# A change to a kernel

A Trainium2 kernel in raw Bass. Each change is traced through the code before it is run; then its result is given, and at the end why.

## The inputs

From the reference program:

~~~python
D_MODEL = 2048
BATCH = 1
SEQ = 256
DEPTH = 1
DEC_BATCH = 8
DEC_SEQ = 4
PAST_LEN = 2048
PAGE_SIZE = 128
CONV_WIDTH = D_MODEL // 2
CONV_K = 3
POOL_WIDTH = D_MODEL // 2
POOL_WINDOWS = (2, 4, 8, 16)
N_POOL_GROUPS = 4
POOL_GROUP = POOL_WIDTH // N_POOL_GROUPS
POOL_STATE = 15
CHUNK = 128
GMLP_WIDTH = D_MODEL // 2
GMLP_HEAD = 128
GMLP_HEADS = GMLP_WIDTH // GMLP_HEAD
N_BRANCH = 3
IN_COLS = 3 * CONV_WIDTH + POOL_WIDTH + 2 * GMLP_WIDTH + N_BRANCH * D_MODEL
N_GROUPS_MOE = 4
EXP_PER_GROUP = 4
N_EXPERTS = N_GROUPS_MOE * EXP_PER_GROUP
TOP_K = 2
D_FF_EXPERT = D_MODEL // 4
EPS = 1e-6
kernel_name = 'hybrid_conv_pool_gmlp_hmoe_step'
_drawn_inputs = setup_inputs
def setup_inputs(seed: int = 0) -> dict:
    key = jax.random.key(seed)
    ks = jax.random.split(key, 32)
    f32 = jnp.float32
    def nrm(k, shape, scale=1.0):
        return jax.random.normal(k, shape, f32) * scale
    D = D_MODEL
    return {
        'x_prompt': nrm(ks[0], (BATCH, SEQ, D)),
        'x_sample': nrm(ks[1], (DEC_BATCH, DEC_SEQ, D)),
        'c_prompt': nrm(ks[2], (BATCH, D)),
        'c_sample': nrm(ks[3], (DEC_BATCH, D)),
        'state_conv': nrm(ks[4], (DEPTH, DEC_BATCH, CONV_K - 1, CONV_WIDTH)),
        'state_pool': nrm(ks[5], (DEPTH, DEC_BATCH, POOL_STATE, POOL_WIDTH)),
        'w_ada': nrm(ks[6], (DEPTH, D, 6 * D), 0.2 * D ** -0.5),
        'b_ada': nrm(ks[7], (DEPTH, 6 * D), 0.01),
        'g_norm1': 1.0 + nrm(ks[8], (DEPTH, D), 0.05),
        'w_in': nrm(ks[9], (DEPTH, D, IN_COLS), D ** -0.5),
        'conv_w': nrm(ks[10], (DEPTH, CONV_K, CONV_WIDTH), CONV_K ** -0.5),
        'pool_w': nrm(ks[11], (DEPTH, N_POOL_GROUPS, POOL_GROUP, POOL_GROUP), POOL_GROUP ** -0.5),
        'pool_scale': 1.0 + nrm(ks[12], (DEPTH, POOL_WIDTH), 0.1),
        'g_v': 1.0 + nrm(ks[13], (DEPTH, GMLP_WIDTH), 0.05),
        'w_s': nrm(ks[14], (DEPTH, GMLP_HEADS, CHUNK, CHUNK), CHUNK ** -0.5),
        'b_s': 1.0 + nrm(ks[15], (DEPTH, GMLP_HEADS, CHUNK), 0.1),
        'w_br': nrm(ks[16], (DEPTH, N_BRANCH, CONV_WIDTH, D), CONV_WIDTH ** -0.5),
        'w_o': nrm(ks[17], (DEPTH, D, D), D ** -0.5),
        'g_norm2': 1.0 + nrm(ks[18], (DEPTH, D), 0.05),
        'w_rg': nrm(ks[19], (DEPTH, D, N_GROUPS_MOE), D ** -0.5),
        'b_rg': nrm(ks[20], (DEPTH, N_GROUPS_MOE), 0.01),
        'w_re': nrm(ks[21], (DEPTH, D, N_EXPERTS), D ** -0.5),
        'b_re': nrm(ks[22], (DEPTH, N_EXPERTS), 0.01),
        'w_gate': nrm(ks[23], (DEPTH, N_EXPERTS, D, D_FF_EXPERT), D ** -0.5),
        'w_up': nrm(ks[24], (DEPTH, N_EXPERTS, D, D_FF_EXPERT), D ** -0.5),
        'w_down': nrm(ks[25], (DEPTH, N_EXPERTS, D_FF_EXPERT, D), D_FF_EXPERT ** -0.5),
        'g_final': 1.0 + nrm(ks[26], (D,), 0.05),
    }
def setup_inputs(seed=0):
    import zlib
    import numpy as np
    out = dict(_drawn_inputs(seed))
    spreads = {}
    factors = {'b_ada': 2.971,
     'pool_scale': 4.403,
     'b_s': 4.389,
     'g_norm2': 4.323,
     'b_rg': 8.0,
     'b_re': 8.0}
    for name, (base, spread) in spreads.items():
        noise = np.random.default_rng([zlib.crc32(name.encode()), seed]).standard_normal(out[name].shape)
        drawn = base * np.exp(spread * noise) if base else spread * noise
        out[name] = __import__('jax').numpy.asarray(drawn.astype(out[name].dtype))
    for name, factor in factors.items():
        out[name] = (out[name] * factor).astype(out[name].dtype)
    return out
~~~

## The kernel

This version passes the check below. Parts that the changes do not touch are left out, as marked.

~~~python
from contextlib import ExitStack
import concourse.bass as bass
from concourse import mybir
from concourse.bass import ds
F32 = mybir.dt.float32
F32R = mybir.dt.float32r
I32 = mybir.dt.int32
ALU = mybir.AluOpType
ACT = mybir.ActivationFunctionType
AX_X = mybir.AxisListType.X
P = 128
D = 2048
KT = D // P
TP = 256
NB, NL = 8, 4
TS = NB * NL
T = TP + TS
TT = [(0, P), (P, P), (TP, TS)]
NSEQ = 1 + NB
W = D // 2
WT = W // P
NPAR = 4
PST = 15
# ... lines 24 to 35 stand in the diff
MIX_RING = 6
MIX_IT = MIX_TILES // MIX_RING
# ... lines 38 to 42 left out
C_BADA, C_G1, C_G2, C_GF, C_GV, C_PS, C_CW = 0, 96, 112, 128, 144, 152, 160
N_PAR = 184
SH1, SC1, GT1, SH2, SC2, GT2 = (KT * i for i in range(6))
class Tally:
    def __init__(self, eng, sem):
        self.eng, self.sem, self.n, self.at = eng, sem, 0, None
    def loop(self, reg, per):
        self.at, self.reg, self.per, self.k = self.n, reg, per, 0
    def end(self, count):
        assert self.k == self.per, (self.k, self.per)
# ... lines 53 to 58 stand in the diff
        else:
            self.k += 1
            self.eng.wait_ge(self.sem, self.reg * self.per + (self.at + self.k))
def build(nc, x_in, c_in, conv_in, pool_in, par_in, inv_in, w_ada, w_mix, w_gt, w_br, w_o, pool_w, w_s, b_s,
          w_r, b_r, w_gate, w_up, w_down, y_out, conv_out, pool_out, v_out):
    ctx = ExitStack()
    with ctx:
        base = (nc.sbuf_base + 31) // 32 * 32
        def at(name, off, shape, dt=F32):
            return nc.alloc_sbuf_tensor_at(name, shape, dt, offset=base + off)
        def size(shape):
            n = 4
            for s in shape[1:]:
                n *= s
            return n
        def region(off, end, *parts):
            out = []
            for name, shape, dt in parts:
                out.append(at(name, off, shape, dt))
# ... lines 78 to 83 stand in the diff
        o_y = o_h + 2 * KT * T * 4
        o_p = o_y + 3 * KT * T * 4
        o_end = 229344 - base
# ... lines 87 to 89 left out
        adaw = [at(f"adaw{k}", (36 + 8 * k) * KB, [P, 4, 512]) for k in range(2)]
        dring = [at(f"dring{k}", 8 * KB * k, [P, D]) for k in range(12)]
# ... lines 92 to 100 stand in the diff
        pps, pst = [pps0, pps1], [pst0, pst1]
        vsq, = region(o_x, o_x + 12 * KB, ("vsq", [P, WT, T], F32))
# ... lines 103 to 106 left out
        mh, ml = region(o_h, o_y, ("mh", [P, KT, T], F32R), ("ml", [P, KT, T], F32R))
# ... lines 108 to 138 stand in the diff
        x_loaded, c_loaded, par_loaded, mixpar_loaded, x1_loaded = (
            sem(n) for n in ("x_loaded", "c_loaded", "par_loaded", "mixpar_loaded", "x1_loaded"))
        slot_loaded = [sem(f"slot_loaded{k}") for k in range(12)]
# ... lines 142 to 146 left out
        pst_stored = [sem("pst_stored0"), sem("pst_stored1")]
        v_stored, conv_stored = sem("v_stored"), sem("conv_stored")
        w_used = sem("w_used")
# ... lines 150 to 176 stand in the diff
            s, h = k // 2, k % 2
# ... lines 178 to 201 left out
        def _(sp):
# ... lines 203 to 303 left out
            with sp.If(rounds > 1):
                with sp.Fori(1, rounds) as r:
                    with sp.Fori(0, NE) as n:
                        for c in range(12):
                            sp.wait_ge(moe_used, r * (12 * NE) + n * 12 + (c + 1 - 12))
# ... lines 309 to 314 stand in the diff
            sp.wait_ge(v_stored, 16)
# ... lines 316 to 318 left out
        def _(gp):
            chain = Tally(gp, pch)
            def select(m, pattern, base_, mult, op, fill):
                return gp.affine_select(out=m, in_=m, compare_op=op, fill=fill, base=base_, pattern=pattern,
# ... lines 323 to 337 stand in the diff
            select(wst[:], [[0, WT], [1, P]], 0, -1, ALU.is_ge, 0.0)
            select(bd[:], [[0, WT], [1, TS]], 0, -1, ALU.is_ge, 0.0).then_inc(masked, 1)
            def smp(ap):
                return ap[:, TP:T].rearrange("p (b l) -> p b l", l=NL)
# ... lines 342 to 409 left out
            for f in range(WT):
                gp.wait_ge(yc_ready, f + 1)
                gp.tensor_copy(ysp[:, 4 * WT + f, :], proj[:, 5 * WT + f, :]).then_inc(ycs_ready, 1)
# ... lines 413 to 418 stand in the diff
            act.sem_inc(sig_ready, 3)
            for s in from_one["scalar"]:
                act.sem_inc(s, 1)
# ... lines 422 to 433 left out
            def modulate(x, a, shift, q, n):
                act.wait_ge(h_ready, n)
                for f in (4 * q, 4 * q + 2):
                    last = act.activation(x[:, f, 0:TP], x[:, f, 0:TP], ACT.Identity, scale=a[:, f, 0:1],
                                          bias=mod[:, shift + f, 0:1])
                last.then_inc(hp_ready, 1)
# ... lines 440 to 466 left out
            for s in range(MIX_RING):
                mix_step(MIX_IT - 1, s, mix_then_gates)
                if s == 0:
                    for f in range(WT):
                        act.wait_ge(pool_mm, f + 1)
                        act.activation(proj[:, 4 * f + 2, :], bank[6 + f % 2][:, 0:T], ACT.Copy,
                                       scale=par[:, C_PS + f:C_PS + f + 1]).then_inc(yb_ready, 1)
# ... lines 474 to 479 stand in the diff
                if s >= 3:
# ... lines 481 to 494 left out
            for q in range(4):
                act.wait_ge(merged_ready, KT + 1)
                act.activation(mh[:, 4 * q:4 * q + 4, :], merged[:, 4 * q:4 * q + 4, :], ACT.Copy).then_inc(mh_ready, 1)
            with act.Fori(0, 4) as v:
                for k in range(3, 9):
# ... lines 500 to 518 stand in the diff
                    act.activation(xg[:, 4 * q:4 * q + 2, :],
# ... lines 520 to 534 left out
            act.wait_ge(rounds_ready, 1)
            rounds = act.value_load(rnd[0:1, 0:1], min_val=1, max_val=-(-T // CAP))
# ... lines 537 to 545 stand in the diff
            chain = Tally(dve, dch)
            dve.sem_inc(x1_ready, 3)
            for s in from_one["vector"]:
                dve.sem_inc(s, 1)
            def tt(out, a, b, op):
                return dve.tensor_tensor(out, a, b, op)
# ... lines 552 to 563 left out
            def smp(ap):
                return ap.rearrange("p (b l) -> p b l", l=NL)
            def seqs(ap):
                return ap[:, 1:NSEQ].unsqueeze(2).broadcast_to([P, NB, NL])
# ... lines 568 to 572 left out
            def scales(a, first, g):
                chain.link(dve.scalar_tensor_tensor(a[:], mod[:, first:first + KT, :], 1.0,
                                                    par[:, g:g + KT].unsqueeze(2).broadcast_to([P, KT, NSEQ]),
                                                    ALU.add, ALU.mult))
            def modulate(x, a, shift, q):
                sl = slice(4 * q, 4 * q + 4)
                def seqs4(ap):
                    return ap[:, :, 1:NSEQ].unsqueeze(3).broadcast_to([P, 4, NB, NL])
                xs = x[:, sl, TP:T].rearrange("p f (b l) -> p f b l", l=NL)
                chain.link(tt(xs, xs, seqs4(a[:, sl, :]), ALU.mult))
                for f in (4 * q + 1, 4 * q + 3):
                    dve.tensor_scalar(x[:, f, 0:TP], x[:, f, 0:TP], a[:, f, 0:1], mod[:, shift + f, 0:1], ALU.mult, ALU.add)
                tt(xs, xs, seqs4(mod[:, shift + 4 * q:shift + 4 * q + 4, :]), ALU.add).then_inc(h_ready, 1)
# ... lines 586 to 674 left out
            for s in range(3):
                for k in (2 * s + 3, 2 * s + 4)[:1 if s == 2 else 2]:
# ... lines 677 to 717 stand in the diff
                dve_ = dst.rearrange("p t (g j) -> p t g j", g=NG)
                return tt(dve_, col(OHG, 4).unsqueeze(3).broadcast_to([P, 3, NG, EPG]),
                          four.unsqueeze(2).broadcast_to([P, 3, NG, EPG]), ALU.mult)
# ... lines 721 to 730 stand in the diff
            chain.link(tt(col(36), col(36), col(37), ALU.mult))
# ... lines 732 to 734 left out
            chain.link(tt(col(26, 4), col(OH2, 4), wide(col(37), 4), ALU.mult))
# ... lines 736 to 762 stand in the diff
                   iota[:].unsqueeze(1).unsqueeze(1).broadcast_to([P, 3, EPG, CAP]),
# ... lines 764 to 773 stand in the diff
                                    bank[5 if q % 2 == 0 else 7].rearrange("p (a n) -> p a n", a=2)).then_inc(xg_d, 1)
                for e in range(EPG):
# ... lines 776 to 779 left out
                    tt(hid[:], sg[:], bank[1].rearrange("p (f c) -> p f c", f=FT)[:, :, CAP:2 * CAP], ALU.mult)\
# ... lines 781 to 809 stand in the diff
            for s in from_one["tensor"]:
                pe.sem_inc(s, 1)
            mm = pe.matmul
            def sums(src, n, b, q_of):
                for f in range(n):
                    if f % q_of == 0:
                        sums.quarter += 1
                        pe.wait_ge(sq_ready, sums.quarter)
                    last = mm(bank[b][:, 0:T], ones[:], src[:, f, :], start=f == 0, stop=f == n - 1)
                last.then_inc(sums_done, 1)
            sums.quarter = 0
            def ada_chunk(buf, j, loaded, value):
# ... lines 822 to 825 left out
                last.then_inc(ada_used, 1)
            def ada_select(n):
# ... lines 828 to 834 stand in the diff
            pe.wait_ge(c_loaded, 16)
# ... lines 836 to 929 left out
            with pe.Fori(0, 5) as v:
                for s in range(3):
                    pe.wait_ge(x1_ready, v * 3 + (s + 1))
# ... lines 933 to 963 stand in the diff
                for h in range(2):
                    rows = slice(64 * h, 64 * h + 64)
                    last = mm(bank[b + h][:, 0:T], ye[rows, P * j:P * j + P], sT[e_before % 2][rows, :], start=True,
                              stop=True, tile_position=(64 * h, 0))
                last.then_inc(scat_done, 1)
            def experts(i):
                pe.wait_ge(oh_ready, i + 1)
                pe.wait_ge(acc_ready, i * (8 * EPG) + 1)
                for dp in range(8):
                    b = [4, 5, 6, 7][dp % 4]
# ... lines 974 to 983 stand in the diff
                for e in range(EPG):
# ... lines 985 to 989 left out
                    for c in range(4):
# ... lines 991 to 1001 left out
                        if c == 0:
                            pe.wait_ge(ye_a, m + 1)
                            pe.wait_ge(ye_d, m + 1)
                        for j in (2 * c, 2 * c + 1):
# ... lines 1006 to 1013 stand in the diff
                    last.then_inc(tr_done, 1)
                    pe.wait_ge(hid_ready, m + 1 + 1)
                    for c in range(FT):
                        k = (c + 11) % 12
                        pe.wait_ge(slot_loaded[k], m * 16 + (16 + slot_uses(k)))
                        for b in range(2):
                            for h in range(2):
                                last = mm(bank[2 + b][CAP * h:CAP * h + CAP, :], hid[:, c, :],
# ... lines 1022 to 1032 stand in the diff
            pe.wait_ge(ye_a, rounds * NE + 1)
# ... lines 1034 to 1040 stand in the diff
    import numpy as np
    import concourse.bacc as bacc
    from concourse.bass_utils import run_bass_kernel_spmd
    (x_prompt, x_sample, c_prompt, c_sample, state_conv, state_pool, w_ada, b_ada, g_norm1, w_in, conv_w, pool_w,
     pool_scale, g_v, w_s, b_s, w_br, w_o, g_norm2, w_rg, b_rg, w_re, b_re, w_gate, w_up, w_down, g_final) = (
        np.asarray(a) for a in (
            x_prompt, x_sample, c_prompt, c_sample, state_conv, state_pool, w_ada, b_ada, g_norm1, w_in, conv_w, pool_w,
            pool_scale, g_v, w_s, b_s, w_br, w_o, g_norm2, w_rg, b_rg, w_re, b_re, w_gate, w_up, w_down, g_final))
    def tiles(a):
        return a.reshape(-1, P, *a.shape[1:]).swapaxes(0, 1)
# ... lines 1051 to 1057 left out
    inv = np.array([[1.0 / min(t + 1, 2 << g) for t in range(16)] for g in range(NPAR)], np.float32)
    inv = np.broadcast_to(inv, (P, NPAR, 16))
# ... lines 1060 to 1064 left out
    w_ot = w_o[0].reshape(KT, P, KT, P).transpose(2, 1, 0, 3)
    pw = pool_w[0].reshape(NPAR, 2, P, 2, P).transpose(2, 0, 1, 3, 4)
# ... lines 1067 to 1073 stand in the diff
    outs = {"y": (P, KT, T), "conv_state": (P, WT, 1 + NB, 2), "pool_state": (WT, P, (1 + NB) * PST), "v": (P, WT, TS)}
    nc = bacc.Bacc("TRN2", target_bir_lowering=False, num_devices=1)
# ... lines 1076 to 1085 left out
~~~

## The check

Each version is built for the chip and then run in the instruction-level simulator with its race detector on. The run must end, and the outputs must be finite and agree with the reference within bounds. A version can fail by a data race, a semaphore race, a deadlock, NaN or inf, wrong values, a read of memory that it has not written, or a refusal by the build. The simulator fills memory that was never written with NaN and refuses most reads of bytes that still belong to an earlier tile.

## Change 1, to the kernel above

~~~diff
--- before.py
+++ after.py
@@ -24,12 +24,15 @@
 HALF = 8
 NSPL = 3
 NE, EPG, NG = 16, 4, 4
+NR = NG + NE
 FF = D // 4
 FT = FF // P
 CAP = 64
+TLO_A = 1280
 EPS = 1e-6
 BIG = 3.0e38
 KB = 1024
+SQ_BEFORE = 5
 ADA1_BLOCKS = 8
 ADA_CHUNKS = 4
 MIX_TILES = 48
@@ -53,6 +56,8 @@
         self.n, self.at = self.at + self.per * count, None
     def link(self, ins):
         ins.then_inc(self.sem, 1)
+        self.after()
+    def after(self):
         if self.at is None:
             self.n += 1
             self.eng.wait_ge(self.sem, self.n)
@@ -78,6 +83,7 @@
                 off += (size(shape) + 31) // 32 * 32
             assert off <= end, (parts[0][0], off, end)
             return out
+        UNITS = [(t_, q) for q in range(4) for t_ in range(3)]
         o_m = 52 * KB
         o_s = o_m + KT * T * 4
         o_h = o_s + 2 * NSPL * HALF * P * 4 + 2 * KB
@@ -92,9 +98,9 @@
         wst, = region(48 * KB, 52 * KB, ("wst", [P, WT, P], F32))
         merged, = region(o_m, o_s, ("merged", [P, KT, T], F32))
         o_x = o_m
-        zzs, ctmp, pp, pa, pb_, pps0, pps1, pst0, pst1 = region(
+        zzs, cst, ctmp, pp, pa, pb_, pps0, pps1, pst0, pst1 = region(
             o_x, o_x + 3 * 4 * KB,
-            ("zzs", [P, WT, NB, 6], F32), ("ctmp", [P, T], F32), ("pp", [P, 16 + TP], F32),
+            ("zzs", [P, WT, NB, 6], F32), ("cst", [P, WT, 1 + NB, 2], F32), ("ctmp", [P, T], F32), ("pp", [P, 16 + TP], F32),
             ("pa", [P, 16 + TP + NB * 20], F32), ("pb_", [P, 16 + TP + NB * 20], F32),
             ("pps0", [P, NB, 20], F32), ("pps1", [P, NB, 20], F32),
             ("pst0", [P, (1 + NB) * PST], F32), ("pst1", [P, (1 + NB) * PST], F32))
@@ -108,31 +114,40 @@
         proj, = region(o_y, o_p, ("proj", [P, MIX_TILES, T], F32))
         ysp, = region(o_y, o_p, ("ysp", [P, MIX_TILES, T], F32R))
         xa, sq1 = region(o_y, o_p, ("xa", [P, KT, T], F32), ("sq1", [P, KT, T], F32))
-        x1, acc, h2 = region(o_y, o_p, ("x1", [P, KT, T], F32), ("acc", [P, KT, T], F32), ("h2", [P, KT, T], F32))
-        sq2, = region(o_y + KT * T * 4, o_p, ("sq2", [P, KT, T], F32))
-        xg, = region(o_y + 2 * KT * T * 4, o_p, ("xg", [P, KT, EPG * CAP], F32))
-        htok, ye, gus, sT0, sT1, hid, sg = region(
-            o_h, o_y, ("htok", [P, 3, D], F32), ("ye", [P, D // 2], F32), ("gus", [P, FF], F32),
-            ("sT0", [P, T], F32), ("sT1", [P, T], F32), ("hid", [P, FT, CAP], F32), ("sg", [P, FT, CAP], F32))
+        x1, = region(o_y, o_p, ("x1", [P, KT, T], F32))
+        h2, = region(o_y + 2 * KT * T * 4, o_p, ("h2", [P, KT, T], F32))
+        thi, ye, sT0, sT1, tlo_a = region(
+            o_h, o_y, ("thi", [P, 3, D], F32R), ("ye", [P, D // 2], F32), ("sT0", [P, T], F32), ("sT1", [P, T], F32),
+            ("tlo_a", [P, TLO_A], F32R))
+        sq4, = region(o_h, o_y, ("sq4", [P, KT, T], F32))
+        tlo, gus = region(o_y + KT * T * 4, o_y + 2 * KT * T * 4, ("tlo", [P, 2, D], F32R), ("gus", [P, FF], F32))
+        xg, hid, sg = region(o_y + 2 * KT * T * 4, o_p, ("xg", [P, KT, EPG * CAP], F32), ("hid", [P, FT, CAP], F32),
+                             ("sg", [P, FT, CAP], F32))
         sT = [sT0, sT1]
-        (mod, par, ident, ones, tri, iota, sel9, wr, br, valid, lg, mk, cb, rk, sc, rnd) = region(
-            o_p, o_end, ("mod", [P, 6 * KT, NSEQ], F32), ("par", [P, N_PAR], F32), ("ident", [P, P], F32),
-            ("ones", [P, P], F32), ("tri", [P, P], F32), ("iota", [P, CAP], F32), ("sel9", [P, NSEQ], F32),
-            ("wr", [P, KT, 20], F32), ("br", [P, 20], F32), ("valid", [P, 3], F32), ("lg", [P, 3, 20], F32),
+        lasting = (
+            ("wr", [P, KT, 32], F32), ("mod", [P, 6 * KT, NSEQ], F32), ("par", [P, N_PAR], F32), ("ident", [P, P], F32),
+            ("ones", [P, P], F32), ("tri", [P, P], F32), ("iota", [P, CAP], F32), ("sel", [P, NR], F32),
+            ("w4", [P, 4], F32), ("br", [P, NR], F32), ("valid", [P, 3], F32), ("lg", [P, 3, NR], F32),
             ("mk", [P, 3, NE], F32), ("cb", [P, 3, NE], F32), ("rk", [P, 3, NE], F32),
             ("sc", [P, 3, 40], F32), ("rnd", [P, 8], I32))
-        o_q = o_p + sum((size(s) + 31) // 32 * 32 for s in (
-            [P, 6 * KT, NSEQ], [P, N_PAR], [P, P], [P, P], [P, P], [P, CAP], [P, NSEQ], [P, KT, 20], [P, 20], [P, 3],
-            [P, 3, 20], [P, 3, NE], [P, 3, NE], [P, 3, NE], [P, 3, 40], [P, 8]))
+        wr, mod, par, ident, ones, tri, iota, sel, w4, br, valid, lg, mk, cb, rk, sc, rnd = region(o_p, o_end, *lasting)
+        scaled, = region(o_p, o_p + size([P, KT, 32]), ("scaled", [P, 2, 2, TS], F32))
+        o_q = o_p + sum((size(shape) + 31) // 32 * 32 for _, shape, _ in lasting)
         cT, part = region(o_q, o_end, ("cT", [P, KT, 32], F32), ("part", [P, 512], F32))
         o_q2 = o_q + 4 * KB
         a1, a2, v_var, v_rs, v_t = region(
             o_q2, o_end, ("a1", [P, KT, NSEQ], F32), ("a2", [P, KT, NSEQ], F32), ("v_var", [P, T], F32),
             ("v_rs", [P, T], F32), ("v_t", [P, T], F32))
         sig, gt = region(o_q2, o_end, ("sig", [P, 3, T], F32), ("gt", [P, 2, T], F32))
-        pw, inv, cst = region(o_q2, o_end, ("pw", [P, NPAR, 2, 2, P], F32), ("inv", [P, NPAR, 16], F32),
-                              ("cst", [P, WT, 1 + NB, 2], F32))
-        oh, gc = region(o_q, o_end, ("oh", [P, 3, EPG * CAP], F32), ("gc", [P, 3, EPG, 2, CAP], F32))
+        pw, inv = region(o_q2, o_end, ("pw", [P, NPAR, 2, 2, P], F32), ("inv", [P, NPAR, 16], F32))
+        sqs, sqt, lgp = region(o_q, o_q2, ("sqs", [P, T], F32), ("sqt", [P, T], F32), ("lgp", [P, T], F32))
+        oh, gc, tlo_b = region(o_q, o_end, ("oh", [P, 3, EPG * CAP], F32R), ("gc", [P, 3, EPG, CAP], F32),
+                               ("tlo_b", [P, D - TLO_A], F32R))
+        def rest_rows(t_, f0, n):
+            if t_ < 2:
+                return tlo[:, t_, f0:f0 + n]
+            return tlo_a[0:TS, f0:f0 + n] if f0 < TLO_A else tlo_b[0:TS, f0 - TLO_A:f0 - TLO_A + n]
+        print('FREE', o_end - o_q)
         bank = [ctx.enter_context(nc.psum_tensor(f"bank{k}", [P, 512], F32)) for k in range(8)]
         def sem(name):
             return ctx.enter_context(nc.semaphore(name))
@@ -150,27 +165,27 @@
         ada_used = sem("ada_used")
         ada_sel = sem("ada_sel")
         sums_done, pool_mm, vtr_done, mix_mm = (sem(n) for n in ("sums_done", "pool_mm", "vtr_done", "mix_mm"))
-        logits_done, htr_done, rank_done = sem("logits_done"), sem("htr_done"), sem("rank_done")
+        logit_sums, logits_done, htr_done, rank_done = (sem(n) for n in ("logit_sums", "logits_done", "htr_done", "rank_done"))
         gath_done, tr_done, st_done, scat_done, moe_used = (
             sem(n) for n in ("gath_done", "tr_done", "st_done", "scat_done", "moe_used"))
         sq_ready, std_ready, part_ready, hh_ready, hi_ready = (
             sem(n) for n in ("sq_ready", "std_ready", "part_ready", "hh_ready", "hi_ready"))
         hp_ready = sem("hp_ready")
         tile_saved = sem("tile_saved")
-        yb_ready, vtok_a, sig_ready, mh_ready, htok_a, exp_ready = (
-            sem(n) for n in ("yb_ready", "vtok_a", "sig_ready", "mh_ready", "htok_a", "exp_ready"))
+        yb_ready, vtok_a, sig_ready, mh_ready, thi_ready, exp_ready, lgp_ready = (
+            sem(n) for n in ("yb_ready", "vtok_a", "sig_ready", "mh_ready", "thi_ready", "exp_ready", "lgp_ready"))
         xg_a, gu_saved, sg_ready, st_ready, ye_a = (
             sem(n) for n in ("xg_a", "gu_saved", "sg_ready", "st_ready", "ye_a"))
-        dch, var_ready, mod_ready, h_ready, hl_ready, lo_ready = (
-            sem(n) for n in ("dch", "var_ready", "mod_ready", "h_ready", "hl_ready", "lo_ready"))
-        vn_ready, vtok_d, yc_ready, merged_ready, ml_ready, x1_ready, h2_ready, htok_d = (
-            sem(n) for n in ("vn_ready", "vtok_d", "yc_ready", "merged_ready", "ml_ready", "x1_ready", "h2_ready",
-                             "htok_d"))
-        exp_in, mk_ready, rounds_ready, oh_ready, gc_ready, xg_d, hid_ready, ye_d, acc_ready, zero_ready, y_ready = (
+        dch, var_ready, mod_ready, h_ready, hl_ready, lo_ready, rs_ready = (
+            sem(n) for n in ("dch", "var_ready", "mod_ready", "h_ready", "hl_ready", "lo_ready", "rs_ready"))
+        vn_ready, vtok_d, yc_ready, merged_ready, ml_ready, x1_ready, tlo_ready = (
+            sem(n) for n in ("vn_ready", "vtok_d", "yc_ready", "merged_ready", "ml_ready", "x1_ready", "tlo_ready"))
+        exp_in, mk_ready, rounds_ready, oh_ready, gc_ready, xg_d, hid_ready, ye_d, acc_ready, round_ready, y_ready = (
             sem(n) for n in ("exp_in", "mk_ready", "rounds_ready", "oh_ready", "gc_ready", "xg_d", "hid_ready",
-                             "ye_d", "acc_ready", "zero_ready", "y_ready"))
-        pch, consts, masked, ya_ready, d_ready, ybs_ready, ycs_ready = (
-            sem(n) for n in ("pch", "consts", "masked", "ya_ready", "d_ready", "ybs_ready", "ycs_ready"))
+                             "ye_d", "acc_ready", "round_ready", "y_ready"))
+        pch, consts, masked, ya_ready, d_ready, ybs_ready, ycs_ready, sqs_ready, hs_ready, tlp_ready, yp_ready = (
+            sem(n) for n in ("pch", "consts", "masked", "ya_ready", "d_ready", "ybs_ready", "ycs_ready", "sqs_ready",
+                             "hs_ready", "tlp_ready", "yp_ready"))
         def mix_unit(it, k):
             if k >= 2 * MIX_RING:
                 it, k = it + 1, k - 2 * MIX_RING
@@ -309,6 +324,7 @@
                             expert_load(n, c)
             for q in range(4):
                 sp.wait_ge(y_ready, q + 1)
+                sp.wait_ge(yp_ready, q + 1)
                 sp.dma_start(y_out[:, 4 * q:4 * q + 4, :], h2[:, 4 * q:4 * q + 4, :]).then_inc(stores, 16)
             sp.wait_ge(stores, 16 * 4)
             sp.wait_ge(conv_stored, 16)
@@ -323,15 +339,16 @@
                                         channel_multiplier=mult)
             gp.memset(bd[:], 0.0)
             gp.memset(ident[:], 0.0)
-            gp.memset(sel9[:], 0.0)
+            gp.memset(sel[:], 0.0)
             gp.memset(tri[:], 1.0)
             gp.memset(valid[:], 1.0)
             chain.link(gp.memset(ones[:], 1.0))
             select(ident[:], [[-1, P]], 0, 1, ALU.not_equal, 1.0)
             for q in range(4):
-                chain.link(select(sel9[:], [[-1, NSEQ]], -32 * q, 1, ALU.not_equal, 1.0))
+                chain.link(select(sel[:], [[-1, NR]], -32 * q, 1, ALU.not_equal, 1.0))
             select(tri[:], [[1, P]], 0, -1, ALU.is_gt, 0.0)
             select(valid[:, 2:3], [[0, 1]], TS, -1, ALU.is_gt, 0.0)
+            gp.iota(w4[:], [[-1, 4]], base=4, channel_multiplier=0, allow_small_or_imprecise_dtypes=True)
             gp.iota(iota[:], [[1, CAP]], base=0, channel_multiplier=0,
                     allow_small_or_imprecise_dtypes=True).then_inc(consts, 1)
             gp.wait_ge(mixpar_loaded, 16 * (5 + NB))
@@ -413,6 +430,53 @@
                 gp.wait_ge(ycs_ready, 2 * f + 1)
                 gp.tensor_tensor(ysp[:, 5 * WT + f, :], proj[:, 5 * WT + f, :],
                                  ysp[:, 4 * WT + f, :].bitcast(F32), ALU.subtract).then_inc(ycs_ready, 1)
+            def add_squares(src, f, sq):
+                if f == 0:
+                    chain.link(gp.tensor_tensor(sqs[:], src, src, ALU.mult))
+                    return
+                chain.link(gp.tensor_tensor(sq, src, src, ALU.mult))
+                last = gp.tensor_tensor(sqs[:], sqs[:], sq, ALU.add)
+                chain.link(last) if f < KT - 1 else last.then_inc(sqs_ready, 1)
+            gp.wait_ge(ada_sel, ADA1_BLOCKS + KT + 1)
+            for f in range(KT):
+                gp.wait_ge(x1_ready, 3 + f + 1)
+                add_squares(x1[:, f, :], f, sqt[:])
+            gp.wait_ge(rs_ready, 1)
+            hs = h2[:, :, TP:T]
+            gp.tensor_tensor(hs, x1[:, :, TP:T], v_rs[:, TP:T].unsqueeze(1).broadcast_to([P, KT, TS]), ALU.mult)\
+                .then_inc(hs_ready, 1)
+            hs4 = hs.rearrange("p f (b l) -> p f b l", l=NL)
+            for k, by in enumerate((a2[:], mod[:, SH2:SH2 + KT, :])):
+                gp.wait_ge(hs_ready, k + 1)
+                gp.tensor_tensor(hs4, hs4, by[:, :, 1:NSEQ].unsqueeze(3).broadcast_to([P, KT, NB, NL]),
+                                 (ALU.mult, ALU.add)[k]).then_inc(hs_ready, 1)
+            for u in range(1, 12, 2):
+                t_, q = UNITS[u]
+                n = TT[t_][1]
+                piece = ye[0:n, 512 * (u // 2 % 2):512 * (u // 2 % 2) + 512]
+                gp.wait_ge(thi_ready, u + 1)
+                gp.tensor_copy(thi[0:n, t_, 512 * q:512 * q + 512], piece).then_inc(tlp_ready, 1)
+                gp.wait_ge(tlp_ready, u)
+                for f in (0, 256):
+                    f0 = 512 * q + f
+                    last = gp.tensor_tensor(rest_rows(t_, f0, 256), piece[:, f:f + 256],
+                                            thi[0:n, t_, f0:f0 + 256].bitcast(F32), ALU.subtract)
+                last.then_inc(tlp_ready, 1)
+            gp.wait_ge(tlp_ready, 12)
+            gp.memset(ye[:], 0.0).then_inc(tlp_ready, 1)
+            for j in range(8):
+                gp.wait_ge(sq_ready, SQ_BEFORE + 2 * j + 2)
+                if j == 0:
+                    chain.link(gp.tensor_tensor(sqs[:], sq4[:, 0, :], sq4[:, 8, :], ALU.add))
+                    continue
+                chain.link(gp.tensor_tensor(sqs[:], sqs[:], sq4[:, j, :], ALU.add))
+                last = gp.tensor_tensor(sqs[:], sqs[:], sq4[:, 8 + j, :], ALU.add)
+                chain.link(last) if j < 7 else last.then_inc(sqs_ready, 1)
+            for f in range(3, KT, 4):
+                chain.link(gp.tensor_scalar(h2[:, f, :], x1[:, f, :], par[:, C_GF + f:C_GF + f + 1], 0.0, ALU.mult, ALU.add))
+            gp.wait_ge(rs_ready, 2)
+            for f in range(3, KT, 4):
+                gp.tensor_tensor(h2[:, f, :], h2[:, f, :], v_rs[:], ALU.mult).then_inc(yp_ready, 1)
         @block.scalar
         def _(act):
             act.sem_inc(tile_saved, MIX_RING)
@@ -474,6 +538,7 @@
                     act.wait_ge(d_ready, WT)
                     for k in range(2):
                         act.wait_ge(pst_stored[k], 16 * WT // 2)
+                    act.wait_ge(conv_stored, 16)
                     act.activation(vsq[:], proj[:, 4 * WT:5 * WT, :], ACT.Square).then_inc(sq_ready, 1)
                 if s == 1:
                     root(2)
@@ -500,19 +565,31 @@
                     split_hi(wo_unit(v, k))
             for k in range(3, 8):
                 split_hi(wo_unit(4, k))
-            for q in range(4):
-                act.wait_ge(x1_ready, 3 + 4 * (q + 1))
-                act.activation(sq2[:, 4 * q:4 * q + 4, :], x1[:, 4 * q:4 * q + 4, :], ACT.Square).then_inc(sq_ready, 1)
             root(3)
-            for q in range(4):
-                modulate(h2, a2, SH2, q, 4 + q + 1)
-            for u in range(0, 12, 2):
+            for f in range(KT):
+                act.wait_ge(h_ready, 4 + f + 1)
+                act.activation(h2[:, f, 0:TP], h2[:, f, 0:TP], ACT.Identity, bias=mod[:, SH2 + f, 0:1])\
+                    .then_inc(hp_ready, 1)
+            act.wait_ge(logit_sums, 1)
+            act.activation(lgp[:], bank[1][:, 0:T], ACT.Copy).then_inc(lgp_ready, 1)
+            def take(u):
+                t_, q = UNITS[u]
+                n = TT[t_][1]
                 act.wait_ge(htr_done, u + 1)
-                n = TT[u // 4][1]
-                act.activation(htok[0:n, u // 4, 512 * (u % 4):512 * (u % 4) + 512], bank[2 + u % 2][0:n, :],
-                               ACT.Copy).then_inc(htok_a, 1)
+                b = bank[2 + u % 6]
+                if u % 2 == 0:
+                    last = act.activation(thi[0:n, t_, 512 * q:512 * q + 512], b[0:n, :], ACT.Copy)
+                else:
+                    if u >= 5:
+                        act.wait_ge(tlp_ready, u - 3)
+                    last = act.activation(ye[0:n, 512 * (u // 2 % 2):512 * (u // 2 % 2) + 512], b[0:n, :], ACT.Copy)
+                last.then_inc(thi_ready, 1)
+            for u in range(7):
+                take(u)
             act.wait_ge(exp_in, 1)
             act.activation(sc[:, :, 31:36], sc[:, :, 26:31], ACT.Exp).then_inc(exp_ready, 1)
+            for u in range(7, 12):
+                take(u)
             def experts(i):
                 for q in range(4):
                     act.wait_ge(gath_done, i * 8 + (2 * q + 1) + 1)
@@ -537,9 +614,10 @@
             with act.Fori(0, rounds) as r:
                 with act.Fori(0, NG) as g:
                     experts(r * NG + g)
-            for q in range(4):
-                act.wait_ge(h2_ready, q + 1)
-                act.activation(sq2[:, 4 * q:4 * q + 4, :], x1[:, 4 * q:4 * q + 4, :], ACT.Square).then_inc(sq_ready, 1)
+            for j in range(8):
+                act.wait_ge(acc_ready, rounds * (8 * NE) + (j + 2))
+                for f in (j, 8 + j):
+                    act.activation(sq4[:, f, :], x1[:, f, :], ACT.Square).then_inc(sq_ready, 1)
             root(4)
         @block.vector
         def _(dve):
@@ -677,41 +755,43 @@
                     split_lo(wo_unit(4, k))
                 save_x1(4, s)
             save_x1(5, 0)
+            scales(a2, SC2, C_G2)
             dve.wait_ge(sums_done, 3)
             rsqrt(bank[0][:, 0:T], D, 3)
-            scales(a2, SC2, C_G2)
-            chain.link(tt(h2[:], x1[:], v_rs[:].unsqueeze(1).broadcast_to([P, KT, T]), ALU.mult))
-            for q in range(4):
-                modulate(h2, a2, SH2, q)
-            for u in range(1, 12, 2):
-                dve.wait_ge(htr_done, u + 1)
-                n = TT[u // 4][1]
-                dve.tensor_copy(htok[0:n, u // 4, 512 * (u % 4):512 * (u % 4) + 512], bank[3][0:n, :]).then_inc(htok_d, 1)
-            dve.memset(ye[:], 0.0)
+            dve.sem_inc(rs_ready, 1)
+            for f in range(KT):
+                dve.scalar_tensor_tensor(h2[:, f, 0:TP], x1[:, f, 0:TP], a2[:, f, 0:1], v_rs[:, 0:TP], ALU.mult,
+                                         ALU.mult).then_inc(h_ready, 1)
+            def rest(u):
+                t_, q = UNITS[u]
+                n = TT[t_][1]
+                dve.wait_ge(thi_ready, u + 1)
+                for f in (0, 256):
+                    f0 = 512 * q + f
+                    last = tt(rest_rows(t_, f0, 256), bank[2 + u % 6][0:n, f:f + 256],
+                              thi[0:n, t_, f0:f0 + 256].bitcast(F32), ALU.subtract)
+                last.then_inc(tlo_ready, 1)
             dve.memset(sT[1][:], 0.0)
             chain.link(dve.memset(lg[:], 0.0))
+            rest(0)
             dve.wait_ge(logits_done, 1)
             for t_, (_, n) in enumerate(TT):
-                last = tt(lg[0:n, t_, :], bank[1][0:n, 32 * t_:32 * t_ + 20], br[0:n, :], ALU.add)
+                last = tt(lg[0:n, t_, :], bank[0][0:n, 32 * t_:32 * t_ + NR], br[0:n, :], ALU.add)
             chain.link(last)
             def col(a, n=1):
                 return sc[:, :, a:a + n]
             def wide(ap, n):
                 return ap.broadcast_to([P, 3, n])
-            def first_of(eq, one, taken):
-                chain.link(dve.tensor_copy(col(one), col(eq)))
-                chain.link(dve.tensor_copy(col(taken), col(eq)))
-                for j in range(1, 4):
-                    chain.link(tt(col(one + j), col(eq + j), col(taken), ALU.is_gt))
-                    chain.link(tt(col(taken), col(taken), col(eq + j), ALU.max))
             def reduce(out, src, op):
                 chain.link(dve.tensor_reduce(out, src, AX_X, op))
-            def top_of(src, m, eq, one, taken):
+            def top_of(src, m, eq, one, w):
                 reduce(col(m), src, ALU.max)
                 chain.link(tt(col(eq, 4), src, wide(col(m), 4), ALU.is_equal))
-                first_of(eq, one, taken)
-            G_MAX, EQ, OHG, TAKEN, SEL, M1, OH1, M2, OH2 = 0, 1, 5, 9, 10, 14, 15, 19, 20
-            top_of(lg[:, :, 0:4], G_MAX, EQ, OHG, TAKEN)
+                chain.link(tt(col(eq, 4), col(eq, 4), w4[:].unsqueeze(1).broadcast_to([P, 3, 4]), ALU.mult))
+                reduce(col(w), col(eq, 4), ALU.max)
+                chain.link(tt(col(one, 4), col(eq, 4), wide(col(w), 4), ALU.is_equal))
+            G_MAX, EQ, OHG, FIRST, SEL, M1, OH1, M2, OH2 = 0, 1, 5, 9, 10, 14, 15, 19, 20
+            top_of(lg[:, :, 0:4], G_MAX, EQ, OHG, FIRST)
             chain.link(tt(col(26, 4), lg[:, :, 0:4], wide(col(G_MAX), 4), ALU.subtract))
             by_group = mk[:].rearrange("p t (g j) -> p t g j", g=NG)
             def spread(dst, four):
@@ -721,10 +801,11 @@
             chain.link(tt(by_group, lg[:, :, 4:20].rearrange("p t (g j) -> p t g j", g=NG),
                           col(OHG, 4).unsqueeze(3).broadcast_to([P, 3, NG, EPG]), ALU.mult))
             reduce(col(SEL, 4), by_group.rearrange("p t g j -> p t j g"), ALU.add)
-            top_of(col(SEL, 4), M1, EQ, OH1, TAKEN)
+            top_of(col(SEL, 4), M1, EQ, OH1, FIRST)
             chain.link(dve.scalar_tensor_tensor(col(SEL, 4), col(OH1, 4), -BIG, col(SEL, 4), ALU.mult, ALU.add))
-            top_of(col(SEL, 4), M2, EQ, OH2, TAKEN)
+            top_of(col(SEL, 4), M2, EQ, OH2, FIRST)
             tt(col(30), col(M2), col(M1), ALU.subtract).then_inc(exp_in, 1)
+            rest(2)
             dve.wait_ge(exp_ready, 1)
             reduce(col(36), col(31, 4), ALU.add)
             chain.link(dve.tensor_scalar(col(37), col(35), 1.0, None, ALU.add))
@@ -736,27 +817,38 @@
             chain.link(tt(col(EQ, 4), col(EQ, 4), col(26, 4), ALU.add))
             chain.link(tt(col(OH1, 4), col(OH1, 4), col(OH2, 4), ALU.add))
             chain.link(tt(col(OHG, 4), col(OHG, 4), valid[:].unsqueeze(2).broadcast_to([P, 3, 4]), ALU.mult))
+            spread(mk[:], col(OH1, 4)).then_inc(mk_ready, 1)
             chain.link(spread(cb[:], col(EQ, 4)))
-            spread(mk[:], col(OH1, 4)).then_inc(mk_ready, 1)
+            rest(4)
+            rest(6)
             dve.wait_ge(rank_done, 1)
             chain.link(dve.scalar_tensor_tensor(rk[:], bank[1][:, 0:3 * NE].rearrange("p (t e) -> p t e", e=NE), 1.0,
                                                 mk[:], ALU.add, ALU.mult))
             chain.link(dve.tensor_scalar(rk[:], rk[:], -1.0, None, ALU.add))
-            chain.link(dve.tensor_reduce(sc[:, 0, 0:1], bank[1][:, 64:64 + NE], AX_X, ALU.max))
-            chain.link(dve.tensor_scalar(sc[:, 0, 1:6], iota[:, 0:5], float(CAP), None, ALU.mult))
+            chain.link(dve.tensor_reduce(sc[:, 0, 8:8 + NE], bank[1][:, 64:64 + 3 * NE].rearrange(
+                "p (t e) -> p e t", e=NE), AX_X, ALU.add))
+            dve.tensor_scalar(sc[:, 0, 1:6], iota[:, 0:5], float(CAP), None, ALU.mult)
+            chain.link(dve.tensor_reduce(sc[:, 0, 0:1], sc[:, 0, 8:8 + NE], AX_X, ALU.max))
             chain.link(tt(sc[:, 0, 1:6], sc[:, 0, 0:1].broadcast_to([P, 5]), sc[:, 0, 1:6], ALU.is_gt))
             chain.link(dve.tensor_reduce(sc[:, 0, 6:7], sc[:, 0, 1:6], AX_X, ALU.add))
             dve.tensor_copy(rnd[:, 0:1], sc[:, 0, 6:7]).then_inc(rounds_ready, 1)
-            dve.memset(acc[:], 0.0).then_inc(zero_ready, 1)
-            dve.wait_ge(zero_ready, 1)
+            rest(8)
+            rest(10)
             def save_scat(j, total):
                 dve.wait_ge(scat_done, total + (j + 1))
                 b = 4 + 2 * (j % 2)
-                pair = acc[:].rearrange("p (h j) t -> p h j t", h=2)[:, :, j, :]
                 for h in range(2):
-                    last = tt(pair[:, h, :], bank[b + h][:, 0:T], pair[:, h, :], ALU.add)
-                last.then_inc(acc_ready, 1)
+                    last = tt(smp(scaled[:, j % 2, h, :]), smp(bank[b + h][:, TP:T]), seqs(mod[:, GT2 + 8 * h + j, :]), ALU.mult)
+                last.then_inc(dch, 1)
+                for h in range(2):
+                    f = 8 * h + j
+                    dve.scalar_tensor_tensor(x1[:, f, 0:TP], bank[b + h][:, 0:TP], mod[:, GT2 + f, 0:1], x1[:, f, 0:TP],
+                                             ALU.mult, ALU.add)
+                chain.after()
+                tt(x1[:].rearrange("p (h j) t -> p h j t", h=2)[:, :, j, TP:T],
+                   x1[:].rearrange("p (h j) t -> p h j t", h=2)[:, :, j, TP:T], scaled[:, j % 2], ALU.add).then_inc(acc_ready, 1)
             def experts(i, g):
+                chain.loop(i, 8 * EPG)
                 four = ds(g * EPG, EPG)
                 dve.wait_ge(gath_done, i * 8 + 1)
                 tt(oh[:].rearrange("p t (e c) -> p t e c", e=EPG),
@@ -764,10 +856,8 @@
                    rk[:, :, four].unsqueeze(3).broadcast_to([P, 3, EPG, CAP]), ALU.is_equal).then_inc(oh_ready, 1)
                 dve.wait_ge(oh_ready, i + 1)
                 dve.wait_ge(st_done, i * EPG + 1)
-                for c in range(2):
-                    last = tt(gc[:, :, :, c, :], oh[:].rearrange("p t (e c) -> p t e c", e=EPG),
-                              cb[:, :, four].unsqueeze(3).broadcast_to([P, 3, EPG, CAP]), ALU.mult)
-                last.then_inc(gc_ready, 1)
+                tt(gc[:], oh[:].bitcast(F32).rearrange("p t (e c) -> p t e c", e=EPG),
+                   cb[:, :, four].unsqueeze(3).broadcast_to([P, 3, EPG, CAP]), ALU.mult).then_inc(gc_ready, 1)
                 for q in range(4):
                     dve.wait_ge(gath_done, i * 8 + (2 * q + 2) + 1)
                     dve.tensor_copy(xg[:, 4 * q + 2:4 * q + 4, :],
@@ -781,29 +871,24 @@
                         .then_inc(hid_ready, 1)
                     dve.wait_ge(moe_used, m1 * 12)
                     dve.tensor_copy(ye[:, 512:1024], bank[3][:]).then_inc(ye_d, 1)
+            dve.wait_ge(rounds_ready, 1)
             rounds = dve.value_load(rnd[0:1, 0:1], min_val=1, max_val=-(-T // CAP))
             with dve.Fori(0, rounds) as r:
                 with dve.Fori(0, NG) as g:
                     experts(r * NG + g, g)
-                dve.tensor_scalar(rk[:], rk[:], -float(CAP), None, ALU.add).then_inc(zero_ready, 1)
-                dve.wait_ge(zero_ready, r + 2)
+                dve.tensor_scalar(rk[:], rk[:], -float(CAP), None, ALU.add).then_inc(round_ready, 1)
+                dve.wait_ge(round_ready, r + 1)
+            chain.loop(rounds, 8 * EPG * NG)
             for j in range(8):
                 save_scat(j, rounds * (8 * NE))
-            dve.wait_ge(acc_ready, rounds * (8 * NE) + 8 + 1)
-            for q in range(4):
-                for f in range(4 * q, 4 * q + 4):
-                    dve.scalar_tensor_tensor(x1[:, f, 0:TP], acc[:, f, 0:TP], mod[:, GT2 + f, 0:1], x1[:, f, 0:TP],
-                                             ALU.mult, ALU.add)
-                    chain.link(tt(smp(acc[:, f, TP:T]), smp(acc[:, f, TP:T]), seqs(mod[:, GT2 + f, :]), ALU.mult))
-                    last = tt(x1[:, f, TP:T], x1[:, f, TP:T], acc[:, f, TP:T], ALU.add)
-                last.then_inc(h2_ready, 1)
             dve.wait_ge(sums_done, 4)
             rsqrt(bank[0][:, 0:T], D, 4)
-            for f in range(KT):
-                last = dve.scalar_tensor_tensor(h2[:, f, :], x1[:, f, :], par[:, C_GF + f:C_GF + f + 1], v_rs[:],
-                                                ALU.mult, ALU.mult)
-                if f % 4 == 3:
-                    last.then_inc(y_ready, 1)
+            dve.sem_inc(rs_ready, 1)
+            for q in range(4):
+                for f in range(4 * q, 4 * q + 3):
+                    last = dve.scalar_tensor_tensor(h2[:, f, :], x1[:, f, :], par[:, C_GF + f:C_GF + f + 1], v_rs[:],
+                                                    ALU.mult, ALU.mult)
+                last.then_inc(y_ready, 1)
         @block.tensor
         def _(pe):
             pe.sem_inc(w_used, NSPL)
@@ -828,7 +913,7 @@
                 pe.wait_ge(part_ready, n + 1 + 1)
                 pe.wait_ge(mod_ready, n + 1)
                 for c in range(4):
-                    last = mm(bank[7][:, NSEQ * c:NSEQ * c + NSEQ], part[:, P * c:P * c + P], sel9[:], start=True, stop=True)
+                    last = mm(bank[7][:, NSEQ * c:NSEQ * c + NSEQ], part[:, P * c:P * c + P], sel[:, 0:NSEQ], start=True, stop=True)
                 last.then_inc(ada_sel, 1)
             pe.wait_ge(consts, 1)
             sums(sq1, KT, 0, 4)
@@ -933,31 +1018,42 @@
                     tile(wo_unit, v, 2 * s, s, mh, ml)
             pe.wait_ge(x1_ready, 16)
             tile(wo_unit, 5, 0, 0, mh, ml)
-            pe.wait_ge(x1_ready, 19)
-            sums(sq2, KT, 0, 4)
-            pe.wait_ge(h_ready, 8)
-            pe.wait_ge(hp_ready, 8)
+            pe.wait_ge(sqs_ready, 1)
+            mm(bank[0][:, 0:T], ones[:], sqs[:], start=True, stop=True).then_inc(sums_done, 1)
+            def logits(q):
+                for c in range(4):
+                    pe.wait_ge(hp_ready, 4 + 4 * q + c + 1)
+                    last = mm(bank[1][32 * c:32 * c + 32, 0:T], wr[:, 4 * q + c, :], h2[:, 4 * q + c, :], start=q == 0,
+                              stop=q == 3, tile_position=(0, 32 * c))
+                if q == 3:
+                    last.then_inc(logit_sums, 1)
+            def turn(units):
+                for u in units:
+                    t_, q = UNITS[u]
+                    c0, n = TT[t_]
+                    if u >= 6:
+                        pe.wait_ge(*((thi_ready, u - 5) if u % 2 else (tlo_ready, u // 2 - 2)))
+                    for f in range(4):
+                        last = mm(bank[2 + u % 6][0:n, P * f:P * f + P], h2[:, 4 * q + f, c0:c0 + n], ident[:],
+                                  start=True, stop=True)
+                    last.then_inc(htr_done, 1)
+            pe.wait_ge(hs_ready, 3)
+            for q in range(4):
+                logits(q)
+                if q in (1, 2):
+                    turn(range(3 * q - 3, 3 * q))
+            pe.wait_ge(lgp_ready, 1)
             for t_, (c0, n) in enumerate(TT):
-                for k in range(KT):
-                    last = mm(bank[1][0:n, 32 * t_:32 * t_ + 20], h2[:, k, c0:c0 + n], wr[:, k, :], start=k == 0,
-                              stop=k == KT - 1)
+                last = mm(bank[0][0:n, 32 * t_:32 * t_ + NR], lgp[:, c0:c0 + n], sel[:], start=True, stop=True)
             last.then_inc(logits_done, 1)
-            for u in range(12):
-                c0, n = TT[u // 4]
-                if u >= 2:
-                    pe.wait_ge(htok_d if u % 2 else htok_a, u // 2)
-                for f in range(4):
-                    last = mm(bank[2 + u % 2][0:n, P * f:P * f + P], h2[:, 4 * (u % 4) + f, c0:c0 + n], ident[:],
-                              start=True, stop=True)
-                last.then_inc(htr_done, 1)
+            turn(range(6, 12))
             pe.wait_ge(mk_ready, 1)
-            for t_ in range(3):
-                for s in range(t_ + 1):
-                    mm(bank[1][:, NE * t_:NE * t_ + NE], tri[:] if s == t_ else ones[:], mk[:, s, :], start=s == 0,
-                       stop=s == t_)
-            for s in range(3):
-                last = mm(bank[1][:, 64:64 + NE], ones[:], mk[:, s, :], start=s == 0, stop=s == 2)
-            last.then_inc(rank_done, 1)
+            marks = mk[:].rearrange("p t e -> p (t e)")
+            mm(bank[1][:, 0:3 * NE], tri[:], marks, start=True, stop=False)
+            mm(bank[1][:, NE:3 * NE].rearrange("p (t e) -> p t e", e=NE), ones[:],
+               mk[:, 0:1, :].broadcast_to([P, 2, NE]), start=False, stop=False)
+            mm(bank[1][:, 2 * NE:3 * NE], ones[:], mk[:, 1, :], start=False, stop=True)
+            mm(bank[1][:, 64:64 + 3 * NE], ones[:], marks, start=True, stop=True).then_inc(rank_done, 1)
             def scatter(j, e_before, total):
                 b = 4 + 2 * (j % 2)
                 pe.wait_ge(acc_ready, total + max(j - 1, 0) + 1)
@@ -974,10 +1070,12 @@
                     if dp >= 4:
                         pe.wait_ge(xg_d if dp % 2 else xg_a, i * 4 + (dp // 2 - 1))
                     for d in range(2):
+                        f0 = P * (2 * dp + d)
                         for t_, (_, n) in enumerate(TT):
-                            last = mm(bank[b][:, 256 * d:256 * d + 256],
-                                      htok[0:n, t_, P * (2 * dp + d):P * (2 * dp + d) + P], oh[0:n, t_, :],
-                                      start=t_ == 0, stop=t_ == 2)
+                            mm(bank[b][:, 256 * d:256 * d + 256], thi[0:n, t_, f0:f0 + P], oh[0:n, t_, :],
+                               start=t_ == 0, stop=False)
+                            last = mm(bank[b][:, 256 * d:256 * d + 256], rest_rows(t_, f0, P), oh[0:n, t_, :],
+                                      start=False, stop=t_ == 2)
                     last.then_inc(gath_done, 1)
                 pe.wait_ge(xg_a, i * 4 + 4)
                 pe.wait_ge(xg_d, i * 4 + 4)
@@ -1006,8 +1104,9 @@
                             scatter(j, e + 1, m * 8)
                     pe.wait_ge(gu_saved, m + 1)
                     for t_, (c0, n) in enumerate(TT):
-                        last = mm(bank[0][:, c0:c0 + n], gc[0:n, t_, e].rearrange("p d c -> p (d c)"), ident[0:n, 0:n],
-                                  start=True, stop=True)
+                        for h in range(2):
+                            last = mm(bank[0][CAP * h:CAP * h + CAP, c0:c0 + n], gc[0:n, t_, e], ident[0:n, 0:n],
+                                      start=True, stop=True, tile_position=(0, CAP * h))
                     last.then_inc(st_done, 1)
                     for f in range(FT):
                         last = mm(bank[1][:, P * f:P * f + P], gus[:, P * f:P * f + P], ident[:], start=True, stop=True)
@@ -1022,11 +1121,11 @@
                                           dring[k][:, 1024 * h + 512 * b:1024 * h + 512 * b + 512], start=c == 0,
                                           stop=c == FT - 1, tile_position=(0, CAP * h))
                         last.then_inc(moe_used, 1)
-            pe.wait_ge(htok_a, 6)
-            pe.wait_ge(htok_d, 6)
+            pe.wait_ge(thi_ready, 12)
+            pe.wait_ge(tlo_ready, 6)
+            pe.wait_ge(tlp_ready, 13)
             pe.wait_ge(rounds_ready, 1)
             rounds = pe.value_load(rnd[0:1, 0:1], min_val=1, max_val=-(-T // CAP))
-            pe.wait_ge(zero_ready, 1)
             with pe.Fori(0, rounds) as r:
                 with pe.Fori(0, NG) as g:
                     experts(r * NG + g)
@@ -1034,7 +1133,8 @@
             pe.wait_ge(ye_d, rounds * NE + 1)
             for j in range(8):
                 scatter(j, NE - 1, rounds * (8 * NE))
-            sums(sq2, KT, 0, 4)
+            pe.wait_ge(sqs_ready, 2)
+            mm(bank[0][:, 0:T], ones[:], sqs[:], start=True, stop=True).then_inc(sums_done, 1)
 def kernel(x_prompt, x_sample, c_prompt, c_sample, state_conv, state_pool, w_ada, b_ada, g_norm1, w_in,
            conv_w, pool_w, pool_scale, g_v, w_s, b_s, w_br, w_o, g_norm2, w_rg, b_rg, w_re, b_re,
            w_gate, w_up, w_down, g_final):
@@ -1067,7 +1167,7 @@
     arrays = {
         "x": tiles(x), "c": tiles(c), "conv": conv, "pool": pool, "params": params, "inv": inv, "w_ada": w_ada[0],
         "w_mix": w_mix, "w_gt": w_gt, "w_br": w_brt, "w_o": w_ot, "pool_w": pw, "w_s": w_s[0].transpose(2, 0, 1),
-        "b_s": b_s[0], "w_r": tiles(np.concatenate([w_rg[0], w_re[0]], axis=1)),
+        "b_s": b_s[0], "w_r": tiles(np.pad(np.concatenate([w_rg[0], w_re[0]], axis=1), ((0, 0), (0, 32 - NR)))),
         "b_r": np.concatenate([b_rg[0], b_re[0]]), "w_gate": w_gate[0], "w_up": w_up[0], "w_down": w_down[0],
     }
     arrays = {f"in_{k}": np.ascontiguousarray(a) for k, a in arrays.items()}
~~~

### Trace

1. Hunks in order.
- Constants `NR`=20, `TLO_A`=1280, `SQ_BEFORE`=5.
- `Tally.after()` is split off `link`.
- `UNITS`: u gives t_=u%3, q=u//3.
- `cst` moves into the `o_x` region.
- Layout: `acc` goes; `thi`, `tlo`, `tlo_a`, `tlo_b` and `oh` are F32R; `sq4` lies over `o_h`; `scaled` over `wr`; `sqs`, `sqt`, `lgp` over `cT`/`part`.
- New semaphores; SP also waits on `yp_ready`.
- gp: `sel`, `w4`, square sums, sample modulation, odd-unit splits, every fourth tile of y.
- ACT: a `conv_stored` wait, bias pass, `lgp`, `take`, squares into `sq4`.
- DVE: `rest`, new `top_of`, `save_scat` adds into `x1`, `chain.loop`.
- PE: column-tiled logits in bank 1, `turn` over banks 2 to 7, rank matmuls, hi/lo gather, split `gc` transpose.
- Host pads `w_r` to 32 columns.

2. Space; one KT·T·4 block is 18432 B.
- `o_x`: 1536+576+1152+1088+1728·2+640·2+544·2 = 10176 ≤ 12288.
- `o_h` (36864): 24576+4096+1152·2+5120 = 36096.
- `tlo`+`gus` = 16384+2048 = 18432, exact. `xg`+`hid`+`sg` = 16384+1024·2 = 18432, exact.
- `sqs`,`sqt`,`lgp` = 3456 ≤ 4096.
- `oh`+`gc`+`tlo_b` = 3072·3 = 9216, equal to the old 3072+6144.
- `lasting` grows by 768 (`wr`) + 32 (`sel`) + 32 (`w4`) = 832 B. o_s = 71680, o_h = 71680+24576+2048 = 98304, o_y = 135168, o_p = 190464. `lasting` = 2048+3456+736+1536+256+96+32+96+32+256+576+480+32 = 9632, so o_q = 200096 and `oh..tlo_b` ends at 209312. `pw`+`inv` end at 204192+4352 = 208544. The limit is 229344−base; the value of `base` is not printed, and a 16 KiB reserve gives 212960, which fits.

3. Does the DVE `chain` survive its two `loop` calls? In `experts`, `chain.loop(i, 32)` sets at=n, k=0. The calls to `save_scat` inside the e loop are left out; PE's `m * 8` scatters imply 8 per expert, 32 per trip, one `dch` increment each. Trip i=0 waits n+1..n+32; i=5 waits 160+n+k; the last trip of one round, i=3, ends at n+128. No `end` is called, so `self.n` is unchanged; `chain.loop(rounds, 128)` waits rounds·128+n+k for k=1..8, then `rsqrt` links continue at k=9 onward. The counts match.

4. In `save_scat`, `scaled[:, j % 2]` is written, `dch` incremented, and `chain.after()` precedes its read. The write at j+2 follows the read at j: the read at j is issued before the `dch` producer of j+1, which `chain.after()` of j+1 waits for; the Trainium skill (PSUM — Partial Sum Buffer) states that the VectorE queue is strict FIFO. Successive updates of `x1[:, f]` are 8 scatters apart, and PE's `acc_ready` wait in `scatter` lies between. `scaled` over `wr`: PE's last `wr` read precedes `logit_sums`, long before `scat_done`.

5. Is the F32R operand use legal? `thi` and `oh` are both F32R in the gather; `gc` reads `oh[:].bitcast(F32)`. Engines writing F32R tiles by ACT copy, gp copy and subtract store values that PE then reads; whether an F32R matmul with n=32 partitions or a DVE `is_equal` into F32R is refused, the Trainium skill does not say. This stays an open build risk.

6. `take`/`rest`/`turn`, banks `2 + u % 6`. PE reuse for u≥6: u=6 (bank 2) waits `tlo_ready` ≥1, meaning `rest(0)`; u=8 ≥2, `rest(2)`; u=10 ≥3, `rest(4)`; u=7 waits `thi_ready` ≥2, meaning `take(1)`. ACT and DVE on one bank are ordered by `dve.wait_ge(thi_ready, u + 1)`. `ye` halves: u=1→0, 3→1, 5→0, 7→1. `take(5)` waits `tlp_ready` ≥2, the subtract of u=1; `take(11)` waits 8, the subtract of u=7 (half 1). The last subtract `then_inc` covers the pair. gp's `wait_ge(tlp_ready, u)` is the copy's count: 1, 3, … 11. All close.

7. Deadlock round exp? PE: logits, turn 0–5, `lgp_ready`, `logits_done`, then turn(6) needs `rest(0)`, done before DVE's `logits_done` wait. ACT does `lgp`, takes 0–6, waits `exp_in`, which needs only `logits_done`. turn(8) needs `rest(2)`, just after `exp_in`. turn(10) needs `rest(4)`, after `mk_ready`, needing `exp_ready` and `take(4)`, both free. `rest(6)` precedes `rank_done`, which needs turn(11), waiting `thi_ready` ≥6. No cycle.

8. Logit accumulation: four groups in bank 1 at quadrants 0, 32, 64, 96, each with `start=q == 0`; the Trainium skill (PSUM — Partial Sum Buffer) calls groups in different quadrants independent. `sel` sums the four. Rank matmuls use one `start=True` on columns 0:48, completed before the `start=True` at 64. Bank 1 overwrite follows `lgp_ready`. Bank 0 `logits_done` write versus `rsqrt` read: `h_ready` → `hp_ready` orders it.

9. Aliases. `tlo` lies in the second block of `o_y`, written after `thi_ready`. `xg` over `h2`: gathers follow `thi_ready` 12. `oh`/`gc`/`tlo_b` from o_q: `tlo_b` spans o_q+6144..9216, over `a1`, `a2`, `v_var` (o_q+5248..6400), `v_rs` (6400..7552), `v_t`. First `tlo_b` write: t_=2, f0≥1280, u=8 (`rest(8)`, f0=1280) and u=11 (gp). Last `v_rs` readers are DVE's stt and gp's `hs`, both before turns 6 to 11 via `hp_ready` and `hs_ready` 3. `tlo_a`/`thi` over `mh`/`ml`: PE's last tile precedes. `sqs` and `sqt` over `cT`/`part`: guarded by `ada_sel`.

10. The tail. ACT square j waits `acc_ready` ≥ rounds·128+j+2, the final save j (count starts at 1). `sq4[:, f]` covers o_h+1152f up to 18432, inside `thi`, whose gather reads precede the final scatters; `ye` at 24576 is clear. gp waits `sq_ready` ≥ 5+2j+2: before come 4 quarters of `sq1` and `vsq`, 5. gp overwrites `sqs` (over `oh`, `gc`): ordered through `acc_ready` ← `scat_done` ← PE. gp's `h2[:, f]` writes over `xg`/`hid`/`sg` follow the same chain. `yp_ready` counts 1..4 match SP.

11. `dve.sem_inc(rs_ready, 1)` after `rsqrt`: a sequencer increment is a completion signal only if `rsqrt` ends in a `chain.link`. Its body is left out; DVE's own next instruction reads `v_rs`, so a link wait before the increment is required there and serves gp too. gp reads `a2` after `rs_ready`, and `scales` links before it.

12. Neighbours on DVE. `spread(mk)` now precedes the linked `spread(cb)`; the later write `tensor_reduce(sc[:, 0, 8:24])` follows `rank_done`. The unlinked `tensor_scalar(sc[:, 0, 1:6])` is followed by a linked reduce before its reader. `dve.wait_ge(rounds_ready, 1)` replaces the removed `zero_ready` wait before `value_load`. `top_of`: weights 4,3,2,1 pick the first maximum. `ye` is zeroed by gp, and PE waits `tlp_ready` 13; `sT[1]` is zeroed on DVE.

13. `cst` at o_x+1536 is overwritten by `vsq`; `act.wait_ge(conv_stored, 16)` closes it.

14. No certain fault appears in the printed lines. The riskiest new access is gp reading `v_rs` behind `dve.sem_inc(rs_ready, 1)`, closed by `gp.wait_ge(rs_ready, 1)` given the link ending `rsqrt`. Next rank the F32R operands and the unprinted loads into the widened `wr`. A pass is the likeliest result.

Verdict before the run: it passes the check (chance of passing: 57 in 100).

### Result

The version passed the check.

## Why change 1 passed

A near version failed with a data race:

~~~text
RaceCondition: Single-core race (core 0)
READ(rnd_137) without proper synchronization with prior op WRITE(rnd_137) which is DVE instruction #573, but this READ is only synchronized with DVE instructions through #572.
Prior Instruction I-2819 : DVE TensorCopy wait:S[dch]>=132 out=[dt.int32@rnd_137_set:[[8, 128], [1, 1]]] in=[dt.float32@sc_136_set+6:[[120, 128], [1, 1]]]  update:S[rounds_ready]++1
Current Instruction I-2827 : DVE TensorLoad out=[R[DVE_tmp_load_rnd_137_2826]] in=[dt.int32@rnd_137_set:[[8, 1], [1, 1]]] 
~~~

From that version to this one:

~~~diff
--- before.py
+++ after.py
@@ -872,4 +872,5 @@
                     dve.wait_ge(moe_used, m1 * 12)
                     dve.tensor_copy(ye[:, 512:1024], bank[3][:]).then_inc(ye_d, 1)
+            dve.wait_ge(rounds_ready, 1)
             rounds = dve.value_load(rnd[0:1, 0:1], min_val=1, max_val=-(-T // CAP))
             with dve.Fori(0, rounds) as r:
~~~

The easiest place to break was DVE's read of `rnd`. In the kernel before the change, `dve.tensor_copy(rnd[:, 0:1], ...)` was followed by `dve.memset(acc[:], 0.0).then_inc(zero_ready, 1)` and `dve.wait_ge(zero_ready, 1)`. That wait, on a later DVE instruction's completion, also covered the copy before `dve.value_load(rnd[0:1, 0:1], ...)`.

The change removes both lines together with `acc`. `rest(8)` and `rest(10)` take their place. They wait only on `thi_ready`, an ACT count that does not depend on the copy. The added `dve.wait_ge(rounds_ready, 1)` restores the order, because the copy itself carries `.then_inc(rounds_ready, 1)`.

The near version lacks exactly that line. Its message names the pair: I-2819, the TensorCopy into `rnd_137` that updates `rounds_ready`, and I-2827, the TensorLoad. The load was synchronized only through DVE #572, while the write is #573.

The rule comes from the message: a DVE read of bytes that DVE has just written needs DVE synchronized with the write, by a wait, such as one on the writer's semaphore or on a later DVE compute instruction's completion, or by an explicit drain. The Trainium skill (VectorE: DVE Perf Modes) agrees, with stale same-engine reads measured on trn2 between consecutive operations. It also says one intervening DVE op removed that hazard, and `rest(8)` and `rest(10)` intervene here, so the checker is stricter than that measurement. That page does not cover a register load. The chip was not run.

The trace in hindsight. Step 12 decided it: the `rounds_ready` wait replaces the removed `zero_ready` wait. Step 14 ranked `v_rs` riskiest instead.

Step 2 is false in "`pw`+`inv` end at 204192+4352 = 208544". `pw` is 4·2·2·128·4 = 8192 B and `inv` is 256 B, so the pair ends at 204192+8448 = 212640, only 320 B under the 212960 that the step assumes. Its values of o_h, o_y, o_p and o_q stand.

Step 9 is false in putting `tlo_b` over `a1` and `a2`. These lie at o_q+4096..5248, under `gc`, and `tlo_b` starts at o_q+6144. Step 10 is false in putting `sqs` over `gc`, because `sqs` spans o_q..o_q+1152, inside `oh` alone.

Step 2 rested on the value of `base`, which is not printed, and steps 3 (`save_scat` calls), 10 (`sq_ready` count) and 11 (`rsqrt` body) on left-out lines. The pass settles the F32R build doubt of step 5, the space and the `wr` loads for the build and simulator only.

To carry over. When a change deletes a block containing a wait on the engine's own semaphore, check which earlier writes that wait also covered. A later `value_load` on the same engine needs a wait that covers the writer, such as one on its increment or on a later compute instruction's, or an explicit drain.
